# A change to a kernel

A Trainium2 kernel in raw Bass. Each change is traced through the code before it is run; then its result is given, and at the end why.

## The inputs

From the reference program:

~~~python
D_MODEL = 1024
BATCH = 1
SEQ = 512
DEPTH = 2
DEC_BATCH = 8
DEC_SEQ = 4
PAST_LEN = 2048
PAGE_SIZE = 128
N_MIXERS = 2
N_ATTN_LAYERS = (DEPTH + 1) // 2
N_CONV_LAYERS = DEPTH // 2
HEAD_DIM = 64
N_HEADS = D_MODEL // HEAD_DIM
N_KV_HEADS = 4
GQA_GROUP = N_HEADS // N_KV_HEADS
WINDOW = 128
BLOCK = WINDOW
WIN_BUF = min(WINDOW, PAST_LEN)
CONV_WIDTH = 31
D_CONV = D_MODEL
N_GROUPS = 4
EXPERTS_PER_GROUP = 8
N_EXPERTS = N_GROUPS * EXPERTS_PER_GROUP
TOP_K_IN_GROUP = 2
D_EXPERT = D_MODEL // 4
EPS = 1e-6
NEG_INF = -1e30
kernel_name = 'hybrid_swa_sink_conformer_hmoe_step'
_drawn_inputs = setup_inputs
def setup_inputs(seed: int = 0) -> dict:
    key = jax.random.key(seed)
    ks = jax.random.split(key, 32)
    f32 = jnp.float32
    def nrm(k, shape, scale):
        return jax.random.normal(k, shape, f32) * scale
    qkv_out = (N_HEADS + 2 * N_KV_HEADS) * HEAD_DIM
    return {
        'x_prompt': nrm(ks[0], (BATCH, SEQ, D_MODEL), 1.0),
        'x_sample': nrm(ks[1], (DEC_BATCH, DEC_SEQ, D_MODEL), 1.0),
        'cache_k': nrm(ks[2], (N_ATTN_LAYERS, DEC_BATCH, WIN_BUF, N_KV_HEADS, HEAD_DIM), 1.0),
        'cache_v': nrm(ks[3], (N_ATTN_LAYERS, DEC_BATCH, WIN_BUF, N_KV_HEADS, HEAD_DIM), 1.0),
        'state_conv': nrm(ks[4], (N_CONV_LAYERS, DEC_BATCH, CONV_WIDTH - 1, D_CONV), 1.0),
        'w_qkv': nrm(ks[5], (N_ATTN_LAYERS, D_MODEL, qkv_out), D_MODEL ** -0.5),
        'w_o': nrm(ks[6], (N_ATTN_LAYERS, N_HEADS * HEAD_DIM, D_MODEL), (N_HEADS * HEAD_DIM) ** -0.5),
        'attn_sinks': nrm(ks[7], (N_ATTN_LAYERS, N_HEADS), 0.5),
        'w_pw1': nrm(ks[8], (N_CONV_LAYERS, D_MODEL, 2 * D_CONV), D_MODEL ** -0.5),
        'b_pw1': nrm(ks[9], (N_CONV_LAYERS, 2 * D_CONV), 0.02),
        'w_dw': nrm(ks[10], (N_CONV_LAYERS, CONV_WIDTH, D_CONV), CONV_WIDTH ** -0.5),
        'b_dw': nrm(ks[11], (N_CONV_LAYERS, D_CONV), 0.02),
        'conv_ln_g': 1.0 + nrm(ks[12], (N_CONV_LAYERS, D_CONV), 0.02),
        'conv_ln_b': nrm(ks[13], (N_CONV_LAYERS, D_CONV), 0.02),
        'w_pw2': nrm(ks[14], (N_CONV_LAYERS, D_CONV, D_MODEL), D_CONV ** -0.5),
        'b_pw2': nrm(ks[15], (N_CONV_LAYERS, D_MODEL), 0.02),
        'norm_mix_g': 1.0 + nrm(ks[16], (DEPTH, D_MODEL), 0.02),
        'norm_ffn_g': 1.0 + nrm(ks[17], (DEPTH, D_MODEL), 0.02),
        'w_group_router': nrm(ks[18], (DEPTH, D_MODEL, N_GROUPS), D_MODEL ** -0.5),
        'b_group_router': nrm(ks[19], (DEPTH, N_GROUPS), 0.01),
        'w_expert_router': nrm(ks[20], (DEPTH, D_MODEL, N_EXPERTS), D_MODEL ** -0.5),
        'b_expert_router': nrm(ks[21], (DEPTH, N_EXPERTS), 0.01),
        'w_gate': nrm(ks[22], (DEPTH, N_EXPERTS, D_MODEL, D_EXPERT), D_MODEL ** -0.5),
        'w_up': nrm(ks[23], (DEPTH, N_EXPERTS, D_MODEL, D_EXPERT), D_MODEL ** -0.5),
        'w_down': nrm(ks[24], (DEPTH, N_EXPERTS, D_EXPERT, D_MODEL), D_EXPERT ** -0.5),
        'final_norm_g': 1.0 + nrm(ks[25], (D_MODEL,), 0.02),
    }
def setup_inputs(seed=0):
    import zlib
    import numpy as np
    out = dict(_drawn_inputs(seed))
    spreads = {}
    factors = {}
    for name, (base, spread) in spreads.items():
        noise = np.random.default_rng([zlib.crc32(name.encode()), seed]).standard_normal(out[name].shape)
        drawn = base * np.exp(spread * noise) if base else spread * noise
        out[name] = jnp.asarray(drawn.astype(out[name].dtype))
    for name, factor in factors.items():
        out[name] = (out[name] * factor).astype(out[name].dtype)
    return out
~~~

## The kernel

This version passes the check below. Parts that the changes do not touch are left out, as marked.

~~~python
from contextlib import ExitStack
import numpy as np
import concourse.bass as bass
from concourse import mybir
from concourse.alu_op_type import AluOpType as ALU
F32 = mybir.dt.float32
F32R = mybir.dt.float32r
I32 = mybir.dt.int32
U32 = mybir.dt.uint32
ACT = mybir.ActivationFunctionType
AX_X = mybir.AxisListType.X
ds = bass.ds
P = 128
D = 1024
KT = D // P
NP, NB, NQ = 512, 8, 4
NS = NB * NQ
T = NP + NS
TH = T // 2
NT = 5
H, HKV, DH = 16, 4, 64
G4 = H // HKV
WIN = 128
# ... lines 24 to 27 left out
NG, EG, NE = 4, 8, 32
NR = NG + NE
F = 256
CAP = 64
HALF = D // 2
NCH = NE + 1
CHUNKS = -(-T // CAP)
PAIRS = 2 * T
# ... lines 36 to 39 left out
RING = 5
# ... lines 41 to 45 left out
def rows_of(t):
    return P if t < 4 else NS
class Steps:
    def __init__(self, eng, sem, start=0):
        self.eng, self.sem, self.start, self.n = eng, sem, start, 0
    def wait_before_last(self):
        self.eng.wait_ge(self.sem, self.start + self.n - 1)
    def done(self, ins):
        ins.then_inc(self.sem, 1)
        self.n += 1
    def wait(self):
        self.eng.wait_ge(self.sem, self.start + self.n)
    def link(self, ins):
        self.done(ins)
        self.wait()
def after(eng, sem, n):
    if not (isinstance(n, int) and n <= 0):
        eng.wait_ge(sem, n)
def settle(eng, sem):
    eng.sem_inc(sem, 1)
def hybrid_step(nc, x_prompt, x_sample, cache_k, cache_v, state_conv, w_qkv, w_o, attn_sinks,
# ... lines 67 to 74 left out
    def sem(name):
        in_use.append(nc.alloc_semaphore(name))
        return in_use[-1]
# ... lines 78 to 81 left out
    with ctx:
        ps = ctx.enter_context(nc.psum_tensor("ps", [P, 8, 512], F32))
        x_T = sb("x_T", [P, KT, T])
        at = {}
# ... lines 86 to 88 left out
        ring = sb("ring", [P, 3, 6144])
# ... lines 90 to 95 left out
        areaC = sb("areaC", [P, KT * T])
        at["S"] = nc.sbuf_base
        areaS = sb("areaS", [P, 5120])
        ident = sb("ident", [P, P])
        ones = sb("ones", [P, P])
        before = sb("before", [P, P])
        slot_no = sb("slot_no", [P, CAP])
# ... lines 103 to 111 left out
        pair_rows = nc.dram_tensor("pair_rows", [PAIRS, D], F32, kind="Internal").ap()
# ... lines 113 to 129 left out
        NK = WIN + NS
# ... lines 131 to 134 left out
        half = lambda a: a.rearrange("p (c t) -> p c t", c=2)
        x_prompt2 = x_prompt.rearrange("b t d -> (b t) d")
        x_sample2 = x_sample.rearrange("b t d -> (b t) d")
        slot = lambda s: (ring[:, s, 0:4096], ring[:, s, 4096:6144]) if s < 3 else \
            (areaA[:, 0:4096], wring[:, :, :, :].rearrange("p a k n -> p (a k n)")) if s == 3 else (h_flat[:, 0:4096], areaS[:, 3072:5120])
        ring_gate = lambda s: slot(s)[0][:, 0:2048].rearrange("p (k f) -> p k f", f=F)
        ring_up = lambda s: slot(s)[0][:, 2048:4096].rearrange("p (k f) -> p k f", f=F)
# ... lines 142 to 145 left out
        def first_columns(sp, name, w, at, landed=None):
# ... lines 147 to 160 left out
        def attention_stage():
# ... lines 162 to 222 left out
            probs_turned, probs_kept, mixed = sem("probs_turned"), sem("probs_kept"), sem("mixed")
            o_high_done, o_ready = sem("o_high_done"), sem("o_ready")
            s_scored, s_step, s_shifted, s_exped = sem("sample_scored"), sem("sample_step"), sem("sample_shifted"), sem("sample_exped")
            s_turned, s_new_turned, s_kept, s_new_kept = sem("sample_turned"), sem("sample_new_turned"), sem("sample_kept"), sem("sample_new_kept")
            s_mixed, s_normed = sem("sample_mixed"), sem("sample_normed")
# ... lines 228 to 233 stand in the diff
            v_bank = lambda t: ps[:, 2 + t // 2, (t % 2) * 256:(t % 2 + 1) * 256] if t < 4 else ps[0:NS, 7, 256:512]
# ... lines 235 to 265 left out
            with nc.Block() as block:
                @block.sync
                def _(sp):
# ... lines 269 to 302 left out
                    sp.dma_start(b_rows[:, 0:NG], b_group_router[0:1, :].to_broadcast([P, NG])).then_inc(route_landed[0], 16)
                    sp.dma_start(b_rows[:, NG:NR], b_expert_router[0:1, :].to_broadcast([P, NE])).then_inc(route_landed[0], 16)
# ... lines 305 to 310 stand in the diff
                        load_down(sp, 0, s, s)
                    for s in range(2):
                        sp.wait_ge(projected[s], NW // 2)
# ... lines 314 to 319 stand in the diff
                    c.done(gp.memset(ident[:, :], 0.0))
                    c.done(gp.memset(ones[:, :], 1.0))
# ... lines 322 to 459 left out
                    def turn(j, n):
                        pe.wait_ge(normed, 4 * j + n + 1)
                        after(pe, probs_kept, 4 * j + n - 1)
                        for a in range(2):
                            for c in halves_of(n):
                                mm = pe.transpose(turned_bank(n)[:, a, c, :], probs[:, j % 2, n, a, c * P:(c + 1) * P], ident[:, :])
                        mm.then_inc(probs_turned, 1)
# ... lines 467 to 929 left out
        def conv_stage():
# ... lines 931 to 959 left out
            VEC_OPS = CW - VEC_FIRST
# ... lines 961 to 1238 left out
        def layernorm_project_stage(l, conv_cols, squares_gathered, away, shift):
# ... lines 1240 to 1260 left out
            class Project:
# ... lines 1262 to 1281 left out
                def gpsimd(self, gp):
                    for k in range(0, KT, 2):
                        cols.x_low(gp, c_T, k)
# ... lines 1285 to 1324 left out
                    def turn(n):
                        for s in range(2):
                            pe.wait_ge(added[s], n)
                            cols.multiply(pe, s, n)
                            sums(2 * n + s - 2, s, isinstance(n, int) and n == 1 and s == 0, False)
# ... lines 1330 to 1367 left out
                    def add(n, last):
                        for s in range(2):
                            v.wait_ge(cols.projected[s], n + 1)
                            xs = half(x_T[:, ds(2 * n + s, 1), :].rearrange("p k t -> p (k t)"))
                            off = chan[:, ds(2 * n + s, 1), V_BPW2:V_BPW2 + 1].rearrange("p k n -> p (k n)")
                            v.scalar_tensor_tensor(xs, ps[:, 2 * s:2 * s + 2, 0:TH], off, xs,
                                                   ALU.add, ALU.add).then_inc(added[s], 1)
                            if not last:
                                cols.low(v, s, n + 1)
# ... lines 1377 to 1386 left out
                def scalar(self, act, last_away):
# ... lines 1388 to 1403 left out
                    def square(n, first, last):
# ... lines 1405 to 1423 left out
        picked = [part(NT * NE).rearrange("p (t e) -> p t e", t=NT) for _ in range(2)]
# ... lines 1425 to 1427 left out
        hot = part(NT * NE).rearrange("p (t e) -> p t e", t=NT)
        match = part(2 * NT * CAP).rearrange("p (c s) -> p c s", s=CAP)
        far, tok_of, pair_of = part(NE), part(NCH), part(NCH)
        pair_no, rank, rank_next, weight = part(2 * NT), part(2 * NT), part(2 * NT), part(2 * NT)
        g_top, g_sum, e_top, e_next, tie = part(NT), part(NT), part(NT), part(NT), part(NT)
        g_exp, g_hot, g_rev = part(NT * NG).rearrange("p (t g) -> p t g", t=NT), part(NT * NG).rearrange("p (t g) -> p t g", t=NT), part(NE)
        counts, over, fullest_hot, most, spill, fullest = part(NE), part(2 * NE), part(NE), part(1), part(1), part(1)
        spill_int, order_int = part(1).bitcast(I32), part(NE).bitcast(I32)
        tok_seq, pair_seq = part(NCH), part(NCH)
# ... lines 1437 to 1443 stand in the diff
        gateup = v_rows
        gated = areaB[:, 5120:5760].rearrange("p (s k r) -> p s k r", s=RING, k=2)
# ... lines 1446 to 1449 left out
        def half_row_numbers(v, steps, number, n, at):
            fars, pairs, toks = far[:, 0:n], pair_of[:, at:at + n], tok_of[:, at:at + n]
            steps.link(v.tensor_scalar(fars, number, 0.0, FAR, ALU.is_equal, ALU.mult))
            steps.link(v.scalar_tensor_tensor(pairs, number, -1.0, fars, ALU.add, ALU.add))
            steps.link(v.tensor_scalar(fars, pairs, float(T), -float(T), ALU.is_ge, ALU.mult))
            steps.link(v.tensor_tensor(toks, pairs, fars, ALU.add))
            steps.link(v.tensor_scalar(toks, toks, 2.0, half_col, ALU.mult, ALU.add))
# ... lines 1457 to 1466 stand in the diff
                for a in range(2):
                    mm = pe.matmul(table(bank)[a * CAP:(a + 1) * CAP, :], match[:, c, :], tagged[c // NT][:, c % NT, :],
                                   start=(c == 0), stop=(c == 2 * NT - 1))
            mm.then_inc(table_made, 1)
        def route_stage(l, finished=()):
# ... lines 1472 to 1481 left out
            match_ready, table_made = sem(f"match_ready{l}"), sem(f"table_made{l}")
# ... lines 1483 to 1487 left out
            with nc.Block() as block:
# ... lines 1489 to 1525 left out
                    def turn(t):
                        r, b = rows_of(t), h_banks[t % 3]
                        if t == 1:
                            pe.wait_ge(inverted, 3)
                        if t >= 3:
                            pe.wait_ge(h_scaled, t - 2)
                        for k in range(KT):
                            mm = pe.transpose(ps[0:r, b + k // 4, (k % 4) * P:(k % 4 + 1) * P],
                                              h_T[:, k, t * P:t * P + r], ident[:, :])
                        mm.then_inc(turned, 1)
# ... lines 1536 to 1571 left out
                def _(v):
# ... lines 1573 to 1627 left out
                    for c in range(2):
# ... lines 1629 to 1635 stand in the diff
                self.e, self.s, self.q, self.odd = e, e % RING, e // RING, e % 2
                self.position = FULL if e == AGAIN else e - (e > AGAIN)
                self.ws, self.wq = self.position % RING, self.position // RING
            def shift(self, d):
# ... lines 1640 to 1662 stand in the diff
                    first_columns(sp, "pw1", w_pw1[0], (0, D))
                def scalar(self, act):
# ... lines 1665 to 1709 stand in the diff
                        r = rows_of(t)
# ... lines 1711 to 1744 stand in the diff
                                             bias=eps_col[0:r]).then_inc(rooted, 1)
                def vector(self, v):
                    def add_up(i):
# ... lines 1748 to 1762 stand in the diff
                    v.wait_ge(final_gain_landed, 16)
# ... lines 1764 to 1769 left out
        def expert_stage(l):
            gathered = [sem(f"rows_gathered{l}{s}") for s in range(RING)]
            scattered = [sem(f"rows_scattered{l}{s}") for s in range(RING)]
            tok_ready, pair_ready = sem(f"tok_ready{l}"), sem(f"pair_ready{l}")
            turned, turned_kept = sem(f"rows_turned{l}"), sem(f"rows_T_kept{l}")
            gateup_done, gateup_kept = sem(f"gateup_done{l}"), sem(f"gateup_kept{l}")
            hid_turned, silued, hid_kept = sem(f"hid_turned{l}"), sem(f"silued{l}"), sem(f"hid_T_kept{l}")
            down_done, out_kept = sem(f"down_done{l}"), sem(f"out_kept{l}")
# ... lines 1778 to 1780 left out
            last = NCH - 1
            AHEAD = RING + 2
            reload_ready = sem(f"reload_no_ready{l}")
            last_half_landed = [sem(f"last_half_landed{l}{a}") for a in range(2)]
# ... lines 1785 to 1789 left out
            def spill_of(eng):
                eng.wait_ge(fullest_ready, 1)
                return eng.value_load(spill_int[0:1, 0:1], min_val=0, max_val=2 * NE)
            def turn_rows(pe, s, odd):
# ... lines 1794 to 1806 stand in the diff
                by_part = gateup[:, s, :].rearrange("p (f k) -> p k f", k=2)
# ... lines 1808 to 1810 left out
            def down(pe, s, odd, ws):
                for k in range(2):
                    for c in range(2):
                        mm = pe.matmul(ps[c * CAP:(c + 1) * CAP, 5 + odd, :], hid_T[:, s, k, :],
                                       ring_down(ws)[:, k, c * HALF:(c + 1) * HALF], start=(k == 0), stop=(k == 1))
# ... lines 1816 to 1829 stand in the diff
                settle(gp, pool_settled)
                return gp.indirect_dma_start(rows_in[:, s, :], None, h_half_rows, bass.IndirectOffsetOnAxis(idx[:, s:s + 1], 0),
                                             bounds_check=2 * T - 1, oob_is_err=False)
            def scatter(gp, s):
# ... lines 1834 to 1844 stand in the diff
                    if l == 1:
                        sp.dma_start(final_gain, final_norm_g.rearrange("(a n) -> a n", a=1).to_broadcast([P, D])).then_inc(final_gain_landed, 16)
                    def load(position, expert):
                        before = position - RING
# ... lines 1849 to 1852 left out
                        else:
                            for a in range(2):
                                ks = slice(a * KT // 2, (a + 1) * KT // 2)
                                for dst, w in ((ring_gate, w_gate), (ring_up, w_up)):
                                    src = w[l, ds(expert, 1)].rearrange("e (p k) f -> p (e k) f", p=P)[:, ks, :]
                                    sp.dma_start(dst(position % RING)[:, ks, :], src).then_inc(last_half_landed[a], 16)
                        sp.wait_ge(down_done, free + 1)
                        load_down(sp, l, expert, position % RING)
# ... lines 1861 to 1869 stand in the diff
                    def fetch(x):
# ... lines 1871 to 1875 left out
                    def store(x):
                        after(gp, scattered[x.s], 16 * x.q)
                        fill_idx(gp, x.s, x.e, pair_ready, pair_of if x.e < RING else pair_seq, RING)
                        gp.wait_ge(pair_ready, x.e + 1)
                        gp.wait_ge(out_kept, x.e + 1)
                        scatter(gp, x.s).then_inc(scattered[x.s], 16)
# ... lines 1882 to 1890 left out
                    for e in range(NCH):
# ... lines 1892 to 1895 left out
                        if e == FULL - 1:
                            gp.tensor_copy(idx[:, 2 * RING:2 * RING + 1], reload_no).then_inc(reload_ready, 1)
                            gp.wait_ge(gateup_done, FULL + 1)
                            gp.wait_ge(reload_ready, 1)
                            reload(slot(FULL % RING)[0][:, 0:2048], w_gate, gateup_again)
                            reload(slot(FULL % RING)[0][:, 2048:4096], w_up, gateup_again)
# ... lines 1902 to 1913 stand in the diff
                        pe.wait_ge(gathered[x.s], 16 * x.q + 16)
                        after(pe, turned_kept, x.e - 1)
                        turn_rows(pe, x.s, x.odd).then_inc(turned, 1)
                    def hidden(x):
                        pe.wait_ge(gateup_kept, x.e + 1)
                        after(pe, hid_kept, x.e)
                        turn_hidden(pe, x.s).then_inc(hid_turned, 1)
                    def out(x):
                        pe.wait_ge(hid_kept, x.e + 1)
                        if x.e == AGAIN:
                            pe.wait_ge(down_again, 16)
                        else:
                            pe.wait_ge(down_landed[l][x.ws], 16 * x.wq + 16)
                        after(pe, out_kept, x.e - 1)
                        down(pe, x.s, x.odd, x.ws).then_inc(down_done, 1)
                    def step(x, first, final):
                        if not final:
# ... lines 1931 to 1946 stand in the diff
                    hidden(Tile(last))
# ... lines 1948 to 1951 left out
                def _(act):
# ... lines 1953 to 1956 left out
                    def hidden(x):
                        act.wait_ge(hid_turned, x.e + 1)
                        after(act, hid_kept, x.e - RING + 1)
                        silu_gate(x.s).then_inc(silued, 1)
                    def step(x, first, final):
                        if not final:
# ... lines 1963 to 1974 stand in the diff
                def _(v):
                    def out(x):
                        v.wait_ge(down_done, x.e + 1)
                        after(v, scattered[x.s], 16 * x.q)
                        keep_out(v, x.s, x.odd).then_inc(out_kept, 1)
                    def hidden(x):
                        v.wait_ge(silued, x.e + 1)
                        after(v, down_done, x.e - RING + 1)
                        times_up(v, x.s).then_inc(hid_kept, 1)
                    def step(x, first, final):
# ... lines 1985 to 1990 stand in the diff
                        match_slots(v, rank_next, next_match)
# ... lines 1992 to 2031 left out
                    spilled = everywhere(v, step)
# ... lines 2033 to 2035 left out
                    combine.vector(v)
# ... lines 2037 to 2046 stand in the diff
                        with eng.Fori(0, CHUNKS - 1) as j:
                            if before_round:
# ... lines 2049 to 2060 stand in the diff
                        fill_idx(gp, 0, e, o["idx_ready"], tok_of, 0)
                        fill_idx(gp, 0, e, o["idx_ready"], pair_of, RING)
                        gp.wait_ge(o["idx_ready"], 2 * n + 2)
                        gather(gp, 0).then_inc(o["gathered"], 16)
                        gp.wait_ge(o["out_kept"], n + 1)
# ... lines 2066 to 2075 stand in the diff
                        pe.wait_ge(o["turned_kept"], n + 1)
                        pe.wait_ge(o["landed"], 48 * n + 48)
                        gate_and_up(pe, 0, 0, 0).then_inc(o["gateup_done"], 1)
                        pe.wait_ge(o["gateup_kept"], n + 1)
                        turn_hidden(pe, 0).then_inc(o["hid_turned"], 1)
# ... lines 2081 to 2084 left out
                def scalar(self, act, spilled):
                    def body(e, n, j):
# ... lines 2087 to 2090 left out
                        act.wait_ge(o["hid_turned"], n + 1)
                        silu_gate(0).then_inc(o["silued"], 1)
                    self.over(act, spilled, body)
                def vector(self, v, spilled):
                    def table_of(j):
# ... lines 2096 to 2102 stand in the diff
                        times_up(v, 0).then_inc(o["hid_kept"], 1)
                        v.wait_ge(o["down_done"], n + 1)
                        keep_out(v, 0, 0).then_inc(o["out_kept"], 1)
# ... lines 2106 to 2142 left out
~~~

## The check

Each version is built for the chip and then run in the instruction-level simulator with its race detector on. The run must end, and the outputs must be finite and agree with the reference within bounds. A version can fail by a data race, a semaphore race, a deadlock, NaN or inf, wrong values, a read of memory that it has not written, or a refusal by the build. The simulator fills memory that was never written with NaN and refuses most reads of bytes that still belong to an earlier tile.

## Change 1, to the kernel above

~~~diff
--- before.py
+++ after.py
@@ -228,6 +228,7 @@
             s_o_turned, s_o_kept, s_o_high, s_o_ready = sem("sample_o_turned"), sem("sample_o_kept"), sem("sample_o_high"), sem("sample_o_ready")
             added = [sem(f"w_o_added{s}") for s in range(2)]
             x_squared, summed = sem("w_o_squared"), sem("w_o_summed")
+            pairs_filled = sem("pairs_filled")
             gateup_landed[0] = [nc.alloc_semaphore(f"gateup_landed0{s}") for s in range(RING)]
             down_landed[0] = [nc.alloc_semaphore(f"down_landed0{s}") for s in range(RING)]
             route_landed[0], route_scaled[0] = nc.alloc_semaphore("route_weights_landed0"), nc.alloc_semaphore("route_weights_scaled0")
@@ -305,6 +306,12 @@
                     for i in range(6, NW):
                         sp.wait_ge(w_ready[i % 2], i // 2)
                         load_weights(sp, i)
+                        if i < 10:
+                            c, a = (i - 6) // 2, (i - 6) % 2
+                            sp.dma_start(pair_rows[c * T + a * NP // 2:c * T + (a + 1) * NP // 2, :],
+                                         x_prompt2[a * NP // 2:(a + 1) * NP // 2, :]).then_inc(pairs_filled, 16)
+                            if a:
+                                sp.dma_start(pair_rows[c * T + NP:(c + 1) * T, :], x_sample2).then_inc(pairs_filled, 16)
                     sp.wait_ge(s_mixed, 1)
                     for s in range(2):
                         load_gateup(sp, 0, s, s)
@@ -314,6 +321,7 @@
                     load_gateup(sp, 0, 2, 2)
                     load_down(sp, 0, 2, 2)
                     sp.wait_ge(kv_stored, 16 * (4 + 2 * NB))
+                    sp.wait_ge(pairs_filled, 16 * 6)
                 @block.gpsimd
                 def _(gp):
                     c = Steps(gp, const_step)
@@ -1437,7 +1445,8 @@
         swap_hot, swapped, order, expert_no, picked_no = part(NE), part(1), part(NE), part(NE), part(NE)
         moved, kept, shift_no, reload_no = part(2), part(2), part(1), part(1)
         assert off[0] <= 3072, off[0]
-        final_gain, final_gain_landed = areaC[:, 3 * D:4 * D], nc.alloc_semaphore("final_gain_landed")
+        late_T = areaC[:, 2560:2560 + T]
+        final_gain, final_gain_landed = areaC[:, 2560 + T:2560 + T + D], nc.alloc_semaphore("final_gain_landed")
         rows_in = areaC[:, 0:RING * HALF].rearrange("p (s n) -> p s n", s=RING)
         rows_T = areaB[:, 0:2560].rearrange("p (s j r) -> p s j r", s=RING, j=4)
         rows_out = areaB[:, 2560:5120].rearrange("p (s n) -> p s n", s=RING)
@@ -1457,10 +1466,10 @@
             steps.link(v.tensor_scalar(pairs, pairs, 2.0, half_col, ALU.mult, ALU.add))
         TABLE_STEPS = 6
         table = lambda bank: ps[:, bank, 256:256 + NE]
-        def make_table(v, steps, match_ready, table_made, n):
+        def make_table(v, steps, match_ready, table_made, n, bank):
             match_slots(v, rank, match_ready)
             v.wait_ge(table_made, n + 1)
-            half_row_numbers(v, steps, table(3), NE, 0)
+            half_row_numbers(v, steps, table(bank), NE, 0)
         def table_matmuls(pe, match_ready, j, table_made, bank):
             for c in range(2 * NT):
                 pe.wait_ge(match_ready, 2 * NT * j + c + 1)
@@ -1629,7 +1638,7 @@
                         s.link(v.tensor_tensor(hot, picked[c], ranks, ALU.mult))
                         s.link(v.tensor_reduce(rank[:, c * NT:(c + 1) * NT], hot, AX_X, ALU.add))
                     s.link(v.tensor_copy(counts, count_cols))
-                    make_table(v, s, match_ready, table_made, 0)
+                    make_table(v, s, match_ready, table_made, 0, 3)
         FULL, AGAIN = 18, 20
         class Tile:
             def __init__(self, e):
@@ -1640,23 +1649,26 @@
                 return Tile(self.e + d)
         tile_of = lambda position: position + (position >= AGAIN)
         flat = ring[:, :, :].rearrange("p s n -> p (s n)")
-        pairs = flat[:, 0:NT * 2 * D].rearrange("p (t c n) -> p t c n", t=NT, c=2)
+        pair = lambda t: ring[:, 0 if t < 3 else 2, (t % 3) * 2 * D:(t % 3 + 1) * 2 * D].rearrange("p (c n) -> p c n", c=2)
         pairs_landed = {}
         def load_pairs(sp, l):
             by_choice = pair_rows.rearrange("(c t) n -> t c n", c=2)
             for t in ORDER:
                 r = rows_of(t)
-                sp.dma_start(pairs[0:r, t], by_choice[t * P:t * P + r]).then_inc(pairs_landed[l][t], 16)
+                sp.dma_start(pair(t)[0:r], by_choice[t * P:t * P + r]).then_inc(pairs_landed[l][t], 16)
         ORDER = (NT - 1,) + tuple(range(NT - 1))
-        x_rows = flat[:, NT * 2 * D:NT * 3 * D].rearrange("p (t n) -> p t n", t=NT)
         diag = areaB[:, 0:NT * P].rearrange("p (t n) -> p t n", t=NT)
         square = areaC[:, D:2 * D]
         ssq, rstd_cols = small[:, 140:145], small[:, 145:150]
-        banks = lambda i: ps[:, 2 * (i % 4):2 * (i % 4) + 2, :]
-        def to_stream(l, out_kept):
+        bank_pairs = (ps[:, 6:8, :], ps[:, 2:4, :], ps[:, 0:2, :], ps[:, 4:6, :])
+        def to_stream(l, out_kept, late_rows, late_kept):
             landed = pairs_landed[l]
             first_scaled, mixed = sem("first_scaled"), sem("pairs_mixed")
             turned, added = sem("mixed_turned"), sem("mixed_added")
+            late_made, late_added = sem("late_made"), sem("late_added")
+            banks = lambda i: bank_pairs[i % 2]
+            late_banks = lambda j: bank_pairs[2 + j % 2][:, :, 0:TH]
+            LATE_KS = (0, 4, 1, 5, 2, 6, 3, 7)
             class Mix:
                 def sync(self, sp):
                     sp.dma_start(state_rows, state_conv[0].rearrange("(i b) r n -> (b r) i n", i=2)).then_inc(state_landed, 16)
@@ -1665,45 +1677,82 @@
                     for i, t in enumerate(ORDER):
                         r = rows_of(t)
                         act.wait_ge(landed[t], 16)
-                        nc.scalar.activation(x_rows[0:r, t, :], pairs[0:r, t, 0, :], ACT.Copy,
+                        nc.scalar.activation(pair(t)[0:r, 0, :], pair(t)[0:r, 0, :], ACT.Copy,
                                              scale=weight[0:r, t:t + 1]).then_inc(first_scaled, 1)
+                def before_last(self, pe):
+                    pass
                 def tensor(self, pe):
-                    pe.wait_ge(out_kept, NCH)
-                    for i, t in enumerate(ORDER):
+                    def turn(i):
+                        t = ORDER[i]
                         r = rows_of(t)
                         pe.wait_ge(mixed, i + 1)
-                        if i >= 4:
-                            pe.wait_ge(added, i - 3)
+                        if i >= 2:
+                            pe.wait_ge(added, i - 1)
                         for k in range(KT):
                             mm = pe.transpose(banks(i)[:, k // 4, (k % 4) * P:(k % 4) * P + r],
-                                              x_rows[0:r, t, k * P:(k + 1) * P], ident[0:r, 0:r])
+                                              pair(t)[0:r, 0, k * P:(k + 1) * P], ident[0:r, 0:r])
                         mm.then_inc(turned, 1)
+                    def late(j):
+                        k = LATE_KS[j]
+                        at = slice(k // 4 * CAP, (k // 4 + 1) * CAP)
+                        after(pe, late_added, j - 1)
+                        for c in range(2):
+                            mm = pe.matmul(late_banks(j)[:, c, :], late_rows[at, (k % 4) * P:(k % 4 + 1) * P], late_T[at, c * TH:(c + 1) * TH],
+                                           start=True, stop=True)
+                        mm.then_inc(late_made, 1)
+                    pe.wait_ge(late_kept, 2)
+                    pe.wait_ge(out_kept, NCH)
+                    turn(0)
+                    for j in range(4):
+                        late(j)
+                    turn(1)
+                    for j in range(4, KT):
+                        late(j)
+                    for i in range(2, NT):
+                        turn(i)
                 def vector(self, v):
                     def mix(i):
                         t = ORDER[i]
                         r = rows_of(t)
                         v.wait_ge(first_scaled, i + 1)
-                        v.scalar_tensor_tensor(x_rows[0:r, t, :], pairs[0:r, t, 1, :], weight[0:r, NT + t:NT + t + 1],
-                                               x_rows[0:r, t, :], ALU.mult, ALU.add).then_inc(mixed, 1)
+                        v.scalar_tensor_tensor(pair(t)[0:r, 0, :], pair(t)[0:r, 1, :], weight[0:r, NT + t:NT + t + 1],
+                                               pair(t)[0:r, 0, :], ALU.mult, ALU.add).then_inc(mixed, 1)
                     def add(i):
                         t = ORDER[i]
                         r = rows_of(t)
                         v.wait_ge(turned, i + 1)
-                        xs = x_T[:, :, t * P:t * P + r]
-                        v.tensor_tensor(xs, banks(i).rearrange("p c (k t) -> p (c k) t", t=P)[:, :, 0:r],
+                        xs = x_T[:, :, t * P:t * P + r].rearrange("p (c k) t -> p c k t", c=2)
+                        v.tensor_tensor(xs, banks(i).rearrange("p c (k t) -> p c k t", t=P)[:, :, :, 0:r],
                                         xs, ALU.add).then_inc(added, 1)
-                    for i in range(NT):
+                    def add_late(j):
+                        v.wait_ge(late_made, j + 1)
+                        xs = half(x_T[:, LATE_KS[j], :])
+                        v.tensor_tensor(xs, late_banks(j), xs, ALU.add).then_inc(late_added, 1)
+                    mix(0)
+                    for j in range(4):
+                        add_late(j)
+                    mix(1)
+                    v.wait_ge(late_added, 4)
+                    add(0)
+                    v.wait_ge(added, 1)
+                    for j in range(4, KT):
+                        add_late(j)
+                    v.wait_ge(late_added, KT)
+                    mix(2)
+                    add(1)
+                    for i in range(3, NT):
                         mix(i)
-                        if i >= 1:
-                            add(i - 1)
+                        add(i - 1)
                     add(NT - 1)
                     v.wait_ge(added, NT)
             return Mix()
-        def to_outputs(l, out_kept):
+        def to_outputs(l, out_kept, late_rows, late_kept):
             landed = pairs_landed[l]
             diag_ready, turned, summed = sem("weights_diag_ready"), sem("x_rows_turned"), sem("final_summed")
             squared, rooted, inverted = sem("final_squared"), sem("final_rooted"), sem("final_inverted")
             y_ready, y_stored = sem("y_ready"), sem("y_stored")
+            banks = lambda i: bank_pairs[i % 4]
+            half_rows = lambda a: a.rearrange("p (c n) -> p c n", c=2)
             class Finish:
                 def sync(self, sp):
                     for i, t in enumerate(ORDER):
@@ -1711,34 +1760,41 @@
                         dst = y_prompt.rearrange("b t d -> (b t) d")[t * P:(t + 1) * P, :] if t < 4 \
                             else y_sample.rearrange("b t d -> (b t) d")
                         sp.wait_ge(y_ready, i + 1)
-                        sp.dma_start(dst, pairs[0:r, t, 1, :]).then_inc(y_stored, 16)
+                        sp.dma_start(dst, pair(t)[0:r, 1, :]).then_inc(y_stored, 16)
                     sp.wait_ge(y_stored, 16 * NT)
+                def turn_x(self, pe, i):
+                    t = ORDER[i]
+                    r = rows_of(t)
+                    for k in range(KT):
+                        pe.matmul(banks(i)[0:r, k // 4, (k % 4) * P:(k % 4 + 1) * P],
+                                  x_T[:, k, t * P:t * P + r], ident[:, :], start=(k % 4 == 0), stop=False)
+                def before_last(self, pe):
+                    self.turn_x(pe, 1)
+                    pe.wait_ge(out_kept, NCH - 1)
+                    self.turn_x(pe, 0)
                 def tensor(self, pe):
-                    def turn_x(i):
-                        t = ORDER[i]
-                        r = rows_of(t)
-                        for k in range(KT):
-                            pe.matmul(banks(i)[0:r, k // 4, (k % 4) * P:(k % 4 + 1) * P],
-                                      x_T[:, k, t * P:t * P + r], ident[:, :], start=(k % 4 == 0), stop=False)
+                    pe.wait_ge(late_kept, 2)
                     pe.wait_ge(out_kept, NCH)
-                    for i in range(4):
-                        turn_x(i)
                     for i, t in enumerate(ORDER):
                         r = rows_of(t)
+                        if i >= 4:
+                            pe.wait_ge(summed, i - 3)
+                        if i >= 2:
+                            self.turn_x(pe, i)
+                        for c in range(2):
+                            at = slice(c * CAP, (c + 1) * CAP)
+                            pe.matmul(banks(i)[0:r, c, :], late_T[at, t * P:t * P + r], late_rows[at, :], start=False, stop=False)
                         pe.wait_ge(landed[t], 16)
                         pe.wait_ge(diag_ready, i + 1)
                         for c in range(2):
-                            mm = pe.matmul(banks(i)[0:r, c, :], diag[0:r, t, 0:r], pairs[0:r, t, 0, c * 512:(c + 1) * 512],
+                            mm = pe.matmul(banks(i)[0:r, c, :], diag[0:r, t, 0:r], pair(t)[0:r, 0, c * 512:(c + 1) * 512],
                                            start=False, stop=True)
                         mm.then_inc(turned, 1)
-                        if i + 4 < NT:
-                            pe.wait_ge(summed, i + 1)
-                            turn_x(i + 4)
                 def scalar(self, act):
                     for i, t in enumerate(ORDER):
                         r = rows_of(t)
                         act.wait_ge(summed, i + 1)
-                        nc.scalar.activation(square[0:r, :], x_rows[0:r, t, :], ACT.Square,
+                        nc.scalar.activation(square[0:r, :], pair(t)[0:r, 0, :], ACT.Square,
                                              accum_out=ssq[0:r, t:t + 1]).then_inc(squared, 1)
                         act.wait_ge(squared, i + 1)
                         nc.scalar.activation(rstd_cols[0:r, t:t + 1], ssq[0:r, t:t + 1], ACT.Sqrt, scale=1.0 / D,
@@ -1748,15 +1804,15 @@
                         t = ORDER[i]
                         r = rows_of(t)
                         v.wait_ge(turned, i + 1)
-                        v.scalar_tensor_tensor(x_rows[0:r, t, :], pairs[0:r, t, 1, :], weight[0:r, NT + t:NT + t + 1],
-                                               banks(i)[0:r].rearrange("p c n -> p (c n)"), ALU.mult, ALU.add).then_inc(summed, 1)
+                        v.scalar_tensor_tensor(half_rows(pair(t)[0:r, 0, :]), half_rows(pair(t)[0:r, 1, :]), weight[0:r, NT + t:NT + t + 1],
+                                               banks(i)[0:r], ALU.mult, ALU.add).then_inc(summed, 1)
                     def finish(i):
                         t = ORDER[i]
                         r = rows_of(t)
                         v.wait_ge(rooted, i + 1)
                         v.reciprocal(rstd_cols[0:r, t:t + 1], rstd_cols[0:r, t:t + 1]).then_inc(inverted, 1)
                         v.wait_ge(inverted, i + 1)
-                        v.scalar_tensor_tensor(pairs[0:r, t, 1, :], x_rows[0:r, t, :], rstd_cols[0:r, t:t + 1], final_gain[0:r, :],
+                        v.scalar_tensor_tensor(pair(t)[0:r, 1, :], pair(t)[0:r, 0, :], rstd_cols[0:r, t:t + 1], final_gain[0:r, :],
                                                ALU.mult, ALU.mult).then_inc(y_ready, 1)
                     for t in ORDER:
                         v.tensor_scalar(diag[:, t, :], ident[:, :], weight[:, t:t + 1], None, ALU.mult).then_inc(diag_ready, 1)
@@ -1794,13 +1850,14 @@
                 for j in range(4):
                     mm = pe.transpose(ps[:, odd, j * P:(j + 1) * P], rows_in[:, s, j * P:(j + 1) * P], ident[:, :])
                 return mm
-            def gate_and_up(pe, s, odd, ws, halves_landed=None):
+            gateup_bank = lambda x: 0 if x.e == last else 2 + x.odd
+            def gate_and_up(pe, s, bank, ws, halves_landed=None):
                 for k in range(KT):
                     if halves_landed and k % (KT // 2) == 0:
                         pe.wait_ge(halves_landed[k // (KT // 2)], 32)
                     rows = rows_T[:, s, k % 4, (k // 4) * CAP:(k // 4 + 1) * CAP]
-                    pe.matmul(ps[0:CAP, 2 + odd, 0:F], rows, ring_gate(ws)[:, k, :], start=(k == 0), stop=(k == KT - 1))
-                    mm = pe.matmul(ps[CAP:P, 2 + odd, 0:F], rows, ring_up(ws)[:, k, :], start=(k == 0), stop=(k == KT - 1))
+                    pe.matmul(ps[0:CAP, bank, 0:F], rows, ring_gate(ws)[:, k, :], start=(k == 0), stop=(k == KT - 1))
+                    mm = pe.matmul(ps[CAP:P, bank, 0:F], rows, ring_up(ws)[:, k, :], start=(k == 0), stop=(k == KT - 1))
                 return mm
             turned_hid = ps[:, 4, 0:2 * P].rearrange("p (k a r) -> p k a r", k=2, a=2)
             def turn_hidden(pe, s):
@@ -1816,14 +1873,21 @@
                 return mm
             def keep_turned(s, odd):
                 return nc.scalar.activation(rows_T[:, s].rearrange("p j r -> p (j r)"), ps[:, odd, :], ACT.Copy)
-            def keep_gateup(s, odd):
-                return nc.scalar.activation(gateup[:, s, :], ps[:, 2 + odd, 0:F], ACT.Copy)
+            def keep_gateup(s, bank):
+                return nc.scalar.activation(gateup[:, s, :], ps[:, bank, 0:F], ACT.Copy)
             def silu_gate(s):
                 return nc.scalar.activation(gated[:, s], turned_hid[:, :, 0, :], ACT.Silu)
             def times_up(v, s):
                 return v.tensor_tensor(hid_T[:, s], gated[:, s], turned_hid[:, :, 1, :], ALU.mult)
             def keep_out(v, s, odd):
                 return v.tensor_copy(rows_out[:, s, :], ps[:, 5 + odd, :])
+            def turn_late(pe, ts):
+                pe.wait_ge(late_step, LATE_STEPS)
+                after(pe, late_kept, ts[0] // 4)
+                for t in ts:
+                    twice = match[0:rows_of(t), 2 * t:2 * t + 2, :].rearrange("p a s -> p (a s)")
+                    mm = pe.transpose(ps[:, 7, (t % 4) * P:(t % 4) * P + rows_of(t)], twice, ident[0:rows_of(t), 0:rows_of(t)])
+                return mm
             def fill_idx(gp, s, e, sem_, of, at):
                 gp.tensor_copy(idx[:, at + s:at + s + 1], of[:, ds(e, 1)]).then_inc(sem_, 1)
             def gather(gp, s):
@@ -1834,11 +1898,13 @@
                 settle(gp, pool_settled)
                 return gp.indirect_dma_start(pair_half_rows, bass.IndirectOffsetOnAxis(idx[:, RING + s:RING + 1 + s], 0), rows_out[:, s, :],
                                              None, bounds_check=2 * PAIRS - 1, oob_is_err=False)
+            pairs_landed[l] = [sem(f"pairs_landed{l}{t}") for t in range(NT)]
             more = overflow(l, turn_rows, gate_and_up, turn_hidden, down, keep_turned, keep_gateup, silu_gate, times_up, keep_out,
                             fill_idx, gather, scatter)
-            pairs_landed[l] = [sem(f"pairs_landed{l}{t}") for t in range(NT)]
-            rows_complete = sem(f"pair_rows_complete{l}")
-            combine = (to_stream, to_outputs)[l](l, out_kept)
+            early_rows_stored = sem(f"early_rows_stored{l}")
+            late_step, late_turned, late_kept = sem(f"late_step{l}"), sem(f"late_turned{l}"), sem(f"late_kept{l}")
+            LATE_DVE, LATE_PE, LATE_ACT, LATE_STEPS = 10, (12, 14), (13, 15), 20
+            combine = (to_stream, to_outputs)[l](l, out_kept, rows_out[:, last % RING, :], late_kept)
             with nc.Block() as block:
                 @block.sync
                 def _(sp):
@@ -1861,9 +1927,10 @@
                     sp.wait_ge(fullest_ready, 1)
                     for e in range(RING, NE):
                         load(e, sp.value_load(order_int[0:1, e:e + 1], min_val=0, max_val=NE - 1))
+                    sp.wait_ge(down_done, last)
+                    sp.wait_ge(early_rows_stored, 1)
+                    load_pairs(sp, l)
                     more.sync(sp, spill_of(sp))
-                    sp.wait_ge(rows_complete, 1)
-                    load_pairs(sp, l)
                     combine.sync(sp)
                 @block.gpsimd
                 def _(gp):
@@ -1902,12 +1969,12 @@
                         if e == FULL:
                             gp.wait_ge(down_done, FULL + 1)
                             reload(slot(FULL % RING)[1], w_down, down_again)
-                        store(Tile(e))
-                    spilled = spill_of(gp)
+                        if e < last:
+                            store(Tile(e))
                     for s in range(RING):
-                        gp.wait_ge(scattered[s], 16 * len(range(s, NCH, RING)))
-                    more.gpsimd(gp, spilled)
-                    gp.sem_inc(rows_complete, 1)
+                        gp.wait_ge(scattered[s], 16 * len(range(s, last, RING)))
+                    gp.sem_inc(early_rows_stored, 1)
+                    more.gpsimd(gp, spill_of(gp))
                 @block.tensor
                 def _(pe):
                     def turn(x):
@@ -1931,16 +1998,21 @@
                             turn(x.shift(1))
                         if not first:
                             hidden(x.shift(-1))
+                        if x.e in LATE_PE:
+                            turn_late(pe, (range(4), (4,))[LATE_PE.index(x.e)]).then_inc(late_turned, 1)
+                        if final:
+                            out(x.shift(-1))
+                            combine.before_last(pe)
                         pe.wait_ge(turned_kept, x.e + 1)
                         if x.e == AGAIN:
                             pe.wait_ge(gateup_again, 32)
                         elif not final:
                             pe.wait_ge(gateup_landed[l][x.ws], 32 * x.wq + 32)
                         after(pe, gateup_kept, x.e - 1)
-                        gate_and_up(pe, x.s, x.odd, x.ws, last_half_landed if final else None).then_inc(gateup_done, 1)
+                        gate_and_up(pe, x.s, gateup_bank(x), x.ws, last_half_landed if final else None).then_inc(gateup_done, 1)
                         if first:
                             table_matmuls(pe, next_match, 0, next_table, 7)
-                        else:
+                        elif not final:
                             out(x.shift(-1))
                     turn(Tile(0))
                     spilled = everywhere(pe, step)
@@ -1963,12 +2035,18 @@
                             turned_rows(x.shift(1))
                         if not first:
                             hidden(x.shift(-1))
+                        if x.e in LATE_ACT:
+                            a = LATE_ACT.index(x.e)
+                            at, n = ((0, NP), (NP, NS))[a]
+                            act.wait_ge(late_turned, a + 1)
+                            nc.scalar.activation(late_T[:, at:at + n], ps[:, 7, 0:n], ACT.Copy).then_inc(late_kept, 1)
                         act.wait_ge(gateup_done, x.e + 1)
                         after(act, hid_turned, x.e - RING + 1)
-                        keep_gateup(x.s, x.odd).then_inc(gateup_kept, 1)
+                        keep_gateup(x.s, gateup_bank(x)).then_inc(gateup_kept, 1)
                     turned_rows(Tile(0))
                     spilled = everywhere(act, step)
                     hidden(Tile(last))
+                    act.wait_ge(late_step, LATE_STEPS)
                     more.scalar(act, spilled)
                     combine.scalar(act)
                 @block.vector
@@ -1985,6 +2063,26 @@
                         if not first:
                             hidden(x.shift(-1))
                             out(x.shift(-1))
+                        if x.e == LATE_DVE:
+                            weigh_late()
+                    def weigh_late():
+                        n = Steps(v, late_step)
+                        is_late, late_weight = fullest_hot, rank_next
+                        twice = match.rearrange("p (t a) s -> p t a s", a=2)
+                        n.link(v.tensor_scalar(is_late, expert_no, order[:, NE - 1:NE], None, ALU.is_equal))
+                        for c in range(2):
+                            n.link(v.tensor_tensor(hot, picked[c], is_late.unsqueeze(1).to_broadcast([P, NT, NE]), ALU.mult))
+                            n.link(v.tensor_reduce(late_weight[:, c * NT:(c + 1) * NT], hot, AX_X, ALU.add))
+                        n.link(v.scalar_tensor_tensor(late_weight, rank, float(CAP), late_weight, ALU.is_lt, ALU.mult))
+                        n.link(v.tensor_tensor(late_weight, late_weight, weight, ALU.mult))
+                        n.done(v.tensor_tensor(weight, weight, late_weight, ALU.subtract))
+                        for c in range(2 * NT):
+                            n.done(v.tensor_scalar(twice[:, c % NT, c // NT, :], slot_no[:, :], rank[:, c:c + 1], late_weight[:, c:c + 1],
+                                                   ALU.is_equal, ALU.mult))
+                        n.wait()
+                        n.link(v.tensor_tensor(twice[:, :, 0, :], twice[:, :, 0, :], twice[:, :, 1, :], ALU.add))
+                        n.done(v.tensor_copy(twice[:, :, 1, :], twice[:, :, 0, :]))
+                        assert n.n == LATE_STEPS
                     def next_rows():
                         n = Steps(v, next_step)
                         n.link(v.tensor_scalar(rank_next, rank, -float(CAP), None, ALU.add))
@@ -2037,10 +2135,10 @@
         def overflow(l, turn_rows, gate_and_up, turn_hidden, down, keep_turned, keep_gateup, silu_gate, times_up, keep_out,
                      fill_idx, gather, scatter):
             names = ("idle match_ready table_made table_ready table_step landed idx_ready gathered turned turned_kept gateup_done "
-                     "gateup_kept hid_turned silued hid_kept down_done out_kept scattered").split()
+                     "gateup_kept hid_turned silued hid_kept down_done out_kept scattered complete").split()
             o = {n: sem(f"more_{n}{l}") for n in names}
             class More:
-                def over(self, eng, spilled, body, before_round=None, before=None):
+                def over(self, eng, spilled, body, before_round=None, before=None, behind=None):
                     with eng.If(spilled > 1):
                         if before:
                             before()
@@ -2049,12 +2147,23 @@
                                 before_round(j)
                             with eng.Fori(0, NE) as e:
                                 body(e, NE * j + e, j)
+                        if behind:
+                            behind()
+                        else:
+                            for t in ORDER:
+                                eng.wait_ge(pairs_landed[l][t], 32)
                 def sync(self, sp, spilled):
+                    def before():
+                        for t in ORDER:
+                            sp.wait_ge(pairs_landed[l][t], 16)
+                    def behind():
+                        sp.wait_ge(o["complete"], 1)
+                        load_pairs(sp, l)
                     def body(e, n, j):
                         sp.wait_ge(o["idle"], n + 1)
                         for dst, src in ((ring_gate(0), w_gate), (ring_up(0), w_up), (ring_down(0), w_down)):
                             sp.dma_start(dst, rows_by_partition(src, l, e)).then_inc(o["landed"], 16)
-                    self.over(sp, spilled, body)
+                    self.over(sp, spilled, body, before=before, behind=behind)
                 def gpsimd(self, gp, spilled):
                     def body(e, n, j):
                         gp.wait_ge(o["table_ready"], j + 1)
@@ -2066,10 +2175,10 @@
                         scatter(gp, 0).then_inc(o["scattered"], 16)
                         gp.wait_ge(o["scattered"], 16 * n + 16)
                         gp.sem_inc(o["idle"], 1)
-                    self.over(gp, spilled, body, before=lambda: gp.sem_inc(o["idle"], 1))
+                    self.over(gp, spilled, body, before=lambda: gp.sem_inc(o["idle"], 1), behind=lambda: gp.sem_inc(o["complete"], 1))
                 def tensor(self, pe, spilled):
                     def table_of(j):
-                        table_matmuls(pe, o["match_ready"], j, o["table_made"], 3)
+                        table_matmuls(pe, o["match_ready"], j, o["table_made"], 4)
                     def body(e, n, j):
                         pe.wait_ge(o["gathered"], 16 * n + 16)
                         turn_rows(pe, 0, 0).then_inc(o["turned"], 1)
@@ -2096,7 +2205,7 @@
                         v.wait_ge(o["idle"], NE * j + 1)
                         s = Steps(v, o["table_step"], (TABLE_STEPS + 1) * j)
                         s.link(v.tensor_scalar(rank, rank, -float(CAP), None, ALU.add))
-                        make_table(v, s, o["match_ready"], o["table_made"], j)
+                        make_table(v, s, o["match_ready"], o["table_made"], j, 4)
                         v.sem_inc(o["table_ready"], 1)
                     def body(e, n, j):
                         v.wait_ge(o["silued"], n + 1)
~~~

### Trace

1. Inventory, in diff order.
 - Attention stage: semaphore `pairs_filled`; six DRAM-to-DRAM copies into `pair_rows`; a wait for 96.
 - `late_T` at areaC 2560:3104; `final_gain` moves to 3104:4128.
 - `make_table` takes a bank: 3 in route, 4 in overflow.
 - Pair tiles go to ring slots 0 and 2, and `x_rows` disappears. Bank pairs become 6-7, 2-3, 0-1, 4-5.
 - `to_stream` and `to_outputs` add the last chunk by matmul.
 - `gateup_bank`, `turn_late`, `weigh_late`, semaphores `late_step/turned/kept`.
 - The last chunk is not scattered, and `load_pairs` is issued earlier.
 - Overflow reloads pairs behind `complete`.

2. Does the fill write all of `pair_rows`? For i=6..9, c=0,0,1,1 and a=0,1,0,1. Rows are c*544+0:256, +256:512, and with a=1 the sample rows 512:544. That is 4+2=6 DMAs, 96 in total, matching `16 * 6`. It needs NW>=10; the definition is left out. The SP waits for them before its block body ends, so layer 0 scatters follow. Unscattered late rows are thus finite in layer 0, and in layer 1 hold layer 0 rows or the fill.

3. Areas. `rows_in` ends at 5*512=2560; `late_T` takes 2560:3104; `final_gain` ends at 4128, below 4352. `square` is 1024:2048 and misses both. Other users of areaC are in lines left out.

4. `weigh_late` steps: 1, then 4, then 1 and 1, then the weight subtraction: 8. Ten matches give 18, the add 19, the copy 20. The assert holds. Each dependent operation follows a `link` or the `n.wait()`; the matches depend on `late_weight`, linked before them. The subtraction, only `done`, is covered by `n.wait()`. `match` and `rank_next` served the next table: PE read `match` in step 0, and Vector at step 10 has passed `down_done` 10, which later PE matmuls signal. The skill page on TensorE says matmuls complete in order.

5. Is the weight right? Tile(32) has position 31, thus `order[:, NE-1]`. Pairs of that expert with rank below 64 move from `weight` to `late_weight`; those above stay scattered with their weight. The rank base is not printed; the mask `before` points at a count from 0. For t=4 only 32 rows are transposed.

6. Transposing: `twice` is [r, 128], with both 64-slot halves equal, giving [128, r] in bank 7 at (t%4)*128. PE step 12 writes t=0..3; ACT step 13 copies 512 columns; PE step 14 waits `late_kept` 1 and writes t=4; ACT step 15 copies 32. ACT 13 needs gateup 14, issued in PE step 13, before PE 14. No cycle. Bank 7's next table was read by Vector before step 10, and PE waits `late_step` 20.

7. Final PE step, e=32: `hidden(31)` waits `gateup_kept` 32, so banks 2 and 3 are read out. `out(31)` needs `hid_kept` 32, produced by ACT `hidden(31)` and Vector `hidden(31)` in their step 32, both before they need gateup 33. `turn_x(1)` fills banks 2-3. `turn_x(0)` waits `out_kept` 32, which frees bank 6; bank 7 was emptied at ACT 15. Gate and up for 32 use bank 0, freed by `turned_kept` 33. `down(32)` uses bank 5. No start flag hits 2, 3, 6 or 7 afterwards, even in overflow, whose banks are 0, 4 and 5.

8. Do early pair loads overwrite live weights? The last position is 31, slot 1. `pair(0..2)` cover slot 0 (6144 floats), `pair(3..4)` slot 2 0:4096. `down_done >= 32` means positions up to 30 are finished. Slot 1 stays intact. The waits on `scattered` use range(s, 32, 5): 7,7,6,6,6; slot 2 has e=2..27, six stores, so 96 is reachable. Vector `out(32)` needs 96 too. DRAM reads follow `early_rows_stored`.

9. `combine.sync` now runs before chunk 32 ends and, in layer 0, writes `state_rows` and the first conv columns. Could these hit areaB or other live tiles? Their definitions are left out. The old pairs and x_rows covered flat 0:15360, so slot 1 was already excluded except nothing: it is 6144:12288, wholly inside. The new pair layout leaves slot 2's 4096:6144 free, consistent with a home there. Printed lines show no clash.

10. Overflow: SP waits each landed at 16 before overwriting slot 0, and `complete` precedes the reload; every consumer waits 32. The first scatter depends on weights loaded after SP's waits, so DRAM reads and writes are ordered. Table bank 4 columns 256:288 share a bank with `turned_hid`, but `idle` and `match_ready` separate the rounds. `late_rows` is rows_out slot 2 and overflow uses slot 0.

11. `to_stream` by hand. PE: turn(0), late 0-3, turn(1), late 4-7, turn 2-4. Vector: mix(0), add_late 0-3, mix(1), wait 4, add(0), wait `added` 1, add_late 4-7, wait 8, mix(2), add(1). late(2) waits `late_added` 1; turn(2) waits `mixed` 3 and `added` 1; add(2) follows mix(3). All reachable. Consecutive late matmuls alternate row halves 0 and 64, but also bank pairs 0-1 and 4-5; reuse waits for the add. LATE_KS k selects partitions k//4*64 and columns (k%4)*128, the layout that `down` writes. Overlapping `x_T` updates on Vector have waits.

12. `to_outputs`: groups open in `turn_x` with start at k=0 and 4, then late matmuls and diag add without start. i=4 reuses banks 6-7 after `summed` 1. Two late matmuls on different row halves go to different banks. For t=4 the diag matmul has K=32 on rows 0-31, while late c=1 used rows 64-127 in the same bank; diag c=0, on rows 0-31, stands between. Overlap looks remote. Weights are read by ACT after `late_step` 20, and by Vector itself after its own wait.

13. Zero times garbage: empty slots of chunk 32 can hold stale rows of earlier chunks. NaN there would spread through the late matmul. `turn_rows` already transposes whole `rows_in` tiles in the passing version and `keep_turned` reads the result, and six earlier chunks wrote the same slot, so finiteness is plausible though its origin is partly hidden.

14. Forecast: no fault found. The riskiest new access is `load_pairs` into ring slots 0 and 2 while chunk 32 computes; `sp.wait_ge(down_done, last)` with the last weights in slot 1 closes it. Remaining doubt rests on hidden placements of `state_rows` and areaC users.

Verdict before the run: it passes the check (chance of passing: 77 in 100).

### Result

The version passed the check. It also gave the right result on a Trainium2 chip.

## Why change 1 passed

A near version failed with a data race:

~~~text
RaceCondition: Single-core race (core 0)
READ(x_T) without proper synchronization with prior op WRITE(x_T) which is DVE instruction #555, but this READ is only synchronized with DVE instructions through #554.
Prior Instruction I-6496 : DVE TensorTensor wait:S[mixed_turned]>=1 out=[dt.float32@x_T_set+512:[[4352, 128], [544, 8], [1, 32]]] in=[dt.float32@ps_set+3072:[[4096, 128], [128, 8], [1, 32]], dt.float32@x_T_set+512:[[4352, 128], [544, 8], [1, 32]]] op=AluOpType.add  update:S[mixed_added]++1
[cut]
~~~

From that version to this one:

~~~diff
--- before.py
+++ after.py
@@ -1735,4 +1735,5 @@
                     v.wait_ge(late_added, 4)
                     add(0)
+                    v.wait_ge(added, 1)
                     for j in range(4, KT):
                         add_late(j)
~~~

The easiest place to break is the Vector sequence in `to_stream`. `add(0)` handles t=4 and updates columns 512:544 of `x_T` for all eight k. `add_late(4)` then reads and rewrites the whole row k = `LATE_KS[4]` = 2, so columns 512:544 overlap.

`v.wait_ge(late_added, 4)` stands before `add(0)` and covers only the first four late adds. `add_late(4)` itself waits `late_made` 5, and that matmul waits `late_added` 3, so neither depends on `added`. Only `v.wait_ge(added, 1)` makes the write complete before the read.

The near version lacks that line. Its message names the prior write: DVE I-6496, waiting `mixed_turned` >= 1, output at `x_T_set+512`, 8 by 32 elements, PSUM input at 3072, which is bank 6, updating `mixed_added`. That is `add(0)`. The reader is not printed; it is likely `add_late(4)`.

The deciding rule is in the VectorE skill page, and the message agrees: consecutive instructions on that engine do not make a read after a write safe without a semaphore. On the other side of the late adds, `v.wait_ge(late_added, KT)` comes before `add(1)`. The given chip run of this version was also right; the near version on a chip is not run.

The trace in hindsight. The forecast was right. Step 11 decides it: it lists "add(0), wait `added` 1, add_late 4-7" and says the `x_T` updates have waits, but it does not show the shared columns or why the wait is needed. Step 14 names `load_pairs` as the riskiest access instead.

Step 7 is false in "No start flag hits 2, 3, 6 or 7 afterwards": `turn_x` for i=4 starts banks 6 and 7 again, after `summed` 1. Step 9 is false in "slot 1 was already excluded": the old layout covered 0:15360, and slot 1 is 6144:12288, as the step then notes.

Step 9 rested on left-out placements, step 2 on the unseen `NW`, step 12 on "looks remote" and step 13 on plausibility. The result settles these doubts for the tested inputs.

To carry over. When whole-row updates are interleaved with column-block updates of one tensor on VectorE, check at each switch that a wait or an explicit drain covers the last write of the other kind; a wait that counts only increments from before that write does not.
